# A change to a kernel

A Trainium2 kernel in raw Bass. Each change is traced through the code before it is run; then its result is given, and at the end why.

## The inputs

From the reference program:

~~~python
D_MODEL = 1024
BATCH = 1
SEQ = 128
DEPTH = 2
DEC_BATCH = 1
DEC_SEQ = 512
PAST_LEN = 128
GRID_W = 64
HEAD_DIM = 64
BLOCK = 128
ROPE_THETA = 10000.0
RET_HEADS = 4
RET_WIDTH = RET_HEADS * HEAD_DIM
GQA_HEADS = 4
GQA_KV_HEADS = 2
GQA_WIDTH = GQA_HEADS * HEAD_DIM
SSD_HEADS = 4
SSD_HEAD_DIM = 64
SSD_INNER = SSD_HEADS * SSD_HEAD_DIM
SSD_GROUPS = 2
SSD_STATE = 128
SSD_CONV = 3
SSD_CONV_DIM = SSD_INNER + 2 * SSD_GROUPS * SSD_STATE
SWA_HEADS = 4
SWA_KV_HEADS = 2
SWA_WIDTH = SWA_HEADS * HEAD_DIM
WINDOW = 128
MIX_WIDTH = RET_WIDTH + GQA_WIDTH + SSD_INNER + SWA_WIDTH
D_FF = -(-(8 * D_MODEL) // (3 * 256)) * 256
IN_SPLITS = (RET_WIDTH, RET_WIDTH, RET_WIDTH, RET_WIDTH,
             GQA_WIDTH, GQA_KV_HEADS * HEAD_DIM, GQA_KV_HEADS * HEAD_DIM,
             SSD_INNER, SSD_CONV_DIM, 2 * SSD_HEADS,
             SWA_WIDTH, SWA_KV_HEADS * HEAD_DIM, SWA_KV_HEADS * HEAD_DIM)
IN_WIDTH = sum(IN_SPLITS)
ALPHA = (2.0 * DEPTH) ** 0.25
~~~

The reference program's inputs, by name, type and shape:

~~~text
x_prompt: float32 [1, 128, 1024]
x_sample: float32 [1, 512, 1024]
cache_gqa_k: float32 [1, 2, 128, 2, 64]
cache_gqa_v: float32 [1, 2, 128, 2, 64]
cache_swa_k: float32 [1, 2, 128, 2, 64]
cache_swa_v: float32 [1, 2, 128, 2, 64]
state_ret: float32 [1, 2, 2, 4, 64, 64]
state_ssd: float32 [1, 2, 2, 4, 64, 128]
c: float32 [1, 1024]
c_ctx: float32 [1024]
ada_w: float32 [2, 1024, 6144]
ada_b: float32 [2, 6144]
w_in: float32 [2, 1024, 3080]
ret_decay: float32 [2, 2, 4]
ret_gn_g: float32 [2, 256]
gqa_q_norm: float32 [2, 64]
gqa_k_norm: float32 [2, 64]
ssd_conv_w: float32 [2, 3, 768]
ssd_conv_b: float32 [2, 768]
ssd_dt_bias: float32 [2, 2, 4]
ssd_a_log: float32 [2, 2, 4]
ssd_d: float32 [2, 4]
ssd_norm_g: float32 [2, 256]
swa_sink: float32 [2, 4]
w_out: float32 [2, 1024, 1024]
ln1_g: float32 [2, 1024]
ln1_b: float32 [2, 1024]
w_ffn_in: float32 [2, 1024, 5632]
w_ffn_out: float32 [2, 2816, 1024]
ln2_g: float32 [2, 1024]
ln2_b: float32 [2, 1024]
~~~

## The kernel

This version passes the check below. Parts that the changes do not touch are left out, as marked.

~~~python
from contextlib import ExitStack
import numpy as np
import concourse.bass as bass
from concourse import mybir
F32 = mybir.dt.float32
F32R = mybir.dt.float32r
ACT = mybir.ActivationFunctionType
ALU = mybir.AluOpType
AX = mybir.AxisListType.X
DM, DEPTH, HD, P = 1024, 2, 64, 128
CTX, LAT = 128, 512
TOK = CTX + LAT
NT = TOK // P
LT = LAT // P
CT = LT
KD = DM // P
HALF = TOK // 2
GRID_W = 64
# ... lines 19 to 22 left out
NMOD = 6 * DM // P
# ... lines 24 to 27 left out
IN_SLABS = [("x", [(1792, 2048)], False), ("b", [(2048, 2304)], False), ("c", [(2304, 2560)], False),
            ("z", [(1536, 1792), (2560, 2568)], True), ("wq", [(2568, 2824)], True), ("wkv", [(2824, 3080)], True),
            ("gq", [(1024, 1280)], True), ("gkv", [(1280, 1536)], True), ("rq", [(0, 256)], False),
# ... lines 31 to 37 stand in the diff
    GROUPS_BEFORE.append(GROUPS_BEFORE[-1] + (NT if _tok else 4))
K_OUT = NIN
K_FF = [K_OUT + KD]
K_DN = []
# ... lines 42 to 51 left out
CONST_COLS = _n
# ... lines 53 to 69 left out
    rows, cols = (n // GRID_W).astype(np.float32), (n % GRID_W).astype(np.float32)
# ... lines 71 to 80 left out
def build(nc, x_prompt, x_sample, cache_gqa_k, cache_gqa_v, cache_swa_k, cache_swa_v, state_ret, state_ssd,
# ... lines 82 to 89 left out
    def at(offset, name, cols, dt=F32, rows=P):
        assert name not in names and offset + cols * 4 <= room, (name, offset + cols * 4, room)
        names.add(name)
        return nc.alloc_sbuf_tensor_at(name, [rows, cols], dt, offset=offset)
    def fixed(name, cols, dt=F32, rows=P):
        nonlocal base
        t = at(base, name, cols, dt, rows)
        base += cols * 4 + 31 & ~31
        return t
    cst = fixed("cst", CONST_COLS)
    h_hi = fixed("h_hi", KD * TOK, F32R)[:].rearrange("p (k t) -> p k t", k=KD)
    h_lo = fixed("h_lo", KD * TOK, F32R)[:].rearrange("p (k t) -> p k t", k=KD)
# ... lines 102 to 110 stand in the diff
    norm_g = fixed("norm_g", 256)
    gn_g = fixed("gn_g", 256)
    ck = [fixed(f"ck{i}", P) for i in range(2)]
    s0 = fixed("s0", 256)[:].rearrange("p (r j e) -> p r j e", r=2, j=2)
    decay = fixed("decay", 12)
    dec = fixed("dec", 5 * 12)[:].rearrange("p (i n) -> p i n", i=5)
    kdec = fixed("kdec", 8)
    dec513 = fixed("dec513", 2)
# ... lines 119 to 121 left out
    sink = fixed("sink", 4)
    nsink = fixed("nsink", 4)
    arena = base
    def region(start):
        here = [arena + start]
        def put(name, cols, dt=F32, rows=P):
            t = at(here[0], name, cols, dt, rows)[:]
            here[0] += cols * 4 + 31 & ~31
            return t
        return put, here
# ... lines 132 to 138 left out
    PAD = TOK + 4
    CON = LAT + 2
    r1, at1 = region(after0)
    xbc_in = r1("xbc_in", 6 * PAD).rearrange("p (m t) -> p m t", m=6)
# ... lines 143 to 146 left out
    at_xb = at1[0] - arena
    xb = r1("xb", NT * 512).rearrange("p (t c) -> p t c", t=NT)
# ... lines 149 to 154 stand in the diff
    yi = r1("yi", 512)
    small = r1("small", 20 * 40).rearrange("p (i c) -> p i c", i=20)
    r2, _ = region(after0)
# ... lines 158 to 160 left out
    r2, _ = region(at_xb)
# ... lines 162 to 171 left out
    after3 = at3[0] - arena
# ... lines 173 to 183 left out
    r4b, _ = region(0)
    rsq = r4b("rsq", NT * 256).rearrange("p (t c) -> p t c", t=NT)
    rstat = r4b("rstat", 4 * 20).rearrange("p (i c) -> p i c", i=4)
    r4c, _ = region(0)
    toep_b = r4c("toep_b", GRID)
    r4d, _ = region(NT * 384 * 4 + 6 * P * 4)
# ... lines 190 to 192 left out
    r7, _ = region(after3 + 27136 + 512)
# ... lines 194 to 196 left out
    r8, _ = region(after0)
# ... lines 198 to 200 left out
    ln_at = x_at - 2 * DM * 4
    x = at(arena + x_at, "x", NT * DM)[:].rearrange("p (t d) -> p t d", t=NT)
    ln_gb = at(arena + ln_at, "ln_gb", 2 * DM)[:].rearrange("p (i d) -> p i d", i=2)
    r5, at5 = region(0)
    NP = max(FF_PARTS)
    a_hi = r5("a_hi", NP * TOK, F32R).rearrange("p (k t) -> p k t", k=NP)
    a_lo = r5("a_lo", NP * TOK, F32R).rearrange("p (k t) -> p k t", k=NP)
# ... lines 208 to 216 stand in the diff
    ln_r = r6("ln_r", 3 * NT).rearrange("p (i t) -> p i t", i=3)
    assert at6[0] - arena <= ln_at, (at6[0] - arena, ln_at)
# ... lines 219 to 221 left out
    ident, ones, upper, lower = k_("ident"), k_("ones"), k_("upper"), k_("lower")
    ps = ctx.enter_context(nc.psum_tensor("ps", [P, 8 * 512], F32))[:]
    bank = [ps[:, 512 * b:512 * (b + 1)] for b in range(8)]
    sems = {}
    def sem(name):
        sems[name] = ctx.enter_context(nc.semaphore(name))
        return sems[name]
    start_in = sem("start_in")
    params_in = sem("params_in")
    x_spilled = sem("x_spilled")
# ... lines 232 to 238 stand in the diff
    params_turned = sem("params_turned")
    params_ready = sem("params_ready")
    cond_ready = sem("cond_ready")
    mod_ready = sem("mod_ready")
# ... lines 243 to 248 left out
    conv_mid = sem("conv_mid")
# ... lines 250 to 275 left out
    mix_ready = sem("mix_ready")
# ... lines 277 to 291 left out
    ret_d = sem("ret_dve")
    ret_a = sem("ret_act")
# ... lines 294 to 302 left out
    back_done = sem("back_done")
    back_ready = sem("back_ready")
    back_turned = sem("back_turned")
    res_added = sem("res_added")
# ... lines 307 to 310 left out
    gate_done = sem("gate_done")
    up_done = sem("up_done")
    silu_ready = sem("silu_ready")
    act_ready = sem("act_ready")
    ahi_ready = sem("ahi_ready")
    alo_ready = sem("alo_ready")
    out_sent = sem("out_sent")
    dve_step = sem("dve_step")
    act_step = sem("act_step")
    pool_step = sem("pool_step")
# ... lines 321 to 337 stand in the diff
    nc.all_engine_barrier(sems_to_clear=range(numbers[0], numbers[-1] + 1))
    with nc.Block() as block:
        @block.sync
        def _(sp):
            n_param = [0]
            def param(out, in_):
                sp.dma_start(out, in_).then_inc(params_in, 16)
# ... lines 345 to 365 stand in the diff
            for h in range(4, 6):
                param(qk_gain[:, h * HD:(h + 1) * HD], lrow(gqa_k_norm).to_broadcast([P, HD]))
            param(norm_g[:], lrow(ssd_norm_g).to_broadcast([P, 256]))
# ... lines 369 to 378 left out
            for i, (kc, vc, v) in enumerate(((cache_swa_k, cache_swa_v, w_v), (cache_gqa_k, cache_gqa_v, g_v))):
                param(ck[i][:], kc[0, bass.ds(l, 1)].rearrange("l s h d -> s (l h d)"))
                param(v[:, 5, :], vc[0, bass.ds(l, 1)].rearrange("l s h d -> s (l h d)"))
            sr = state_ret[0].rearrange("l r (j g) d e -> g l d (r j) e", g=2)
# ... lines 383 to 409 stand in the diff
                    sp.dma_start(ln_gb[:, 0, :], lrow(ln1_g).to_broadcast([P, DM])).then_inc(ln_in[0], 16)
                    sp.dma_start(ln_gb[:, 1, :], lrow(ln1_b).to_broadcast([P, DM])).then_inc(ln_in[0], 16)
            up_v = w_ffn_in.rearrange("l (k p) (u c) -> p (l k) u c", p=P, u=2)
            dn_v = w_ffn_out.rearrange("l (k p) c -> p (l k) c", p=P)
            first_ff = 0
            for part, nf in enumerate(FF_PARTS):
                with sp.Fori(0, (nf) // 2) as pair:
                    i = pair * 2
                    for b in range(2):
                        sp.wait_ge(lo_ready, i + (K_FF[part] + b - 1))
                        dst = raw[b][:, 0:KD * 2 * P].rearrange("p (k u c) -> p k u c", k=KD, u=2)
                        for u in range(2):
# ... lines 422 to 427 stand in the diff
                    sp.dma_start(ln_gb[:, 1, :], lrow(ln2_b).to_broadcast([P, DM])).then_inc(ln_in[1], 16)
                with sp.Fori(0, (KD) // 2) as pair:
                    m = pair * 2
                    for b in range(2):
                        sp.wait_ge(lo_ready, m + (K_DN[part] + b - 1))
                        sp.dma_start(slab(raw[b], nf, P),
                                     dn_v[:, bass.ds(l * NFF + first_ff, nf), bass.ds(m * P + b * P, P)]
# ... lines 435 to 441 stand in the diff
                elif any(K_FF[i] <= q < K_DN[i] for i in range(len(FF_PARTS))):
                    total += 32
# ... lines 444 to 455 left out
        def slab_read(eng, k):
            if k < NIN:
                return eng.wait_ge(in_done, GROUPS_BEFORE[k + 1])
            if k < K_FF[0]:
                return eng.wait_ge(back_done, 2 * (k - K_OUT + 1) + START)
# ... lines 461 to 478 left out
        def split_lo(eng, k, i=None):
            n, b = slab_size(k), k % 2
            eng.wait_ge(hi_ready, k + 1 if i is None else i + (k + 1))
            eng.tensor_tensor(w_lo[b][:, 0:n], raw[b][:, 0:n], w_hi[b][:, 0:n].bitcast(F32),
                              ALU.subtract).then_inc(lo_ready, 1)
# ... lines 484 to 495 left out
        NI = len(items)
        @block.tensor
        def _(pe):
            freed = {}
            def take(b, by, value):
                if b in freed:
                    pe.wait_ge(*freed[b])
# ... lines 503 to 520 stand in the diff
                for k in range(KD):
                    i = n * KD + k
# ... lines 523 to 526 left out
                    pe.transpose(bank[6 + k % 2][:, 0:P], source(CT, k), ident).then_inc(fm_turned, 1)
# ... lines 528 to 531 left out
            def three(out, a_h, a_l, b_h, b_l, first, last):
                pe.matmul(out, a_h, b_h, start=first, stop=False)
                pe.matmul(out, a_h, b_l, start=False, stop=False)
                return pe.matmul(out, a_l, b_h, start=False, stop=last)
            def project(k):
# ... lines 537 to 539 left out
                pe.wait_ge(lo_ready, k + 1)
# ... lines 541 to 552 left out
                else:
                    for m in range(2):
                        for n in range(2):
                            take(g % 4, in_out, g + 1)
                            for q in range(KD):
                                cols, mc = slice(n * HALF, (n + 1) * HALF), slice(m * P, (m + 1) * P)
# ... lines 559 to 561 left out
                            g += 1
# ... lines 563 to 568 stand in the diff
            for m in range(4):
                take(4 + m, st_ready, m + 1)
# ... lines 571 to 665 left out
                    masked = [(tiles.index(o), m) for o, m in ((t - 1, "before"), (t + 1, "after"))
                              if name == "w" and t != CT and o in tiles]
# ... lines 668 to 754 left out
            mixes = [mix_r, mix_g, mix_s, mix_w]
# ... lines 756 to 778 stand in the diff
            pe.wait_ge(h_ready, 3 * KD)
            first_ff = 0
            for part, nf in enumerate(FF_PARTS):
                k0 = K_FF[part]
                with pe.Fori(0, (nf) // 2) as pair:
                    i = pair * 2
                    for b in range(2):
                        wh = w_hi[b][:, 0:KD * 2 * P].rearrange("p (k u c) -> p k u c", k=KD, u=2)
                        wl = w_lo[b][:, 0:KD * 2 * P].rearrange("p (k u c) -> p k u c", k=KD, u=2)
                        pe.wait_ge(lo_ready, i + (k0 + b + 1))
                        f = first_ff + b
                        for u in range(2):
                            for half in range(2):
                                pe.wait_ge(silu_ready if u == 0 else act_ready, i * 2 + (2 * f + 1 + half))
                                for q in range(KD):
                                    cols = slice(half * HALF, (half + 1) * HALF)
# ... lines 795 to 803 stand in the diff
                return ac.activation(out, in_, func, **kw)
# ... lines 805 to 815 stand in the diff
                    i, b = n * KD + k, k % 2
# ... lines 817 to 819 left out
                    if shift is None:
                        act(hmid[:, b, 0:LAT], bank[4 + b])
                        act(hmid[:, b, LAT:TOK], bank[6 + b][:, 0:P]).then_inc(fm_mid, 1)
                    else:
                        act(hmid[:, b, 0:LAT], bank[4 + b], ACT.Identity,
# ... lines 825 to 830 stand in the diff
            tok_out = {"z": None, "wq": w_qk[:, :, 0:256], "gq": g_qk[:, :, 0:256], "rv": r_v, "rg": r_g}
            def leave(k):
                name, _, tok = IN_SLABS[k]
# ... lines 834 to 852 left out
                for m in range(2):
                    for half in range(2):
                        b = bank[g % 4]
                        ac.wait_ge(in_done, g + 1)
                        if name in ("rq", "rk"):
                            dst = (rqT if name == "rq" else rkT)[:, m, half * HALF:(half + 1) * HALF]
# ... lines 859 to 867 left out
                        g += 1
# ... lines 869 to 880 stand in the diff
                        act(xbc[:, m, 0:CON + P], xbc[:, m, 0:CON + P], ACT.Silu).then_inc(conv_out, 1)
                    act(small[:, 9, 0:8], a_log[:], ACT.Exp)
                    ac.wait_ge(sp_d, 1)
                    act(small[:, 3, :], small[:, 2, :], ACT.Exp, scale=-1.0).then_inc(sp_a, 1)
                if k == 4:
                    ac.wait_ge(sp_d, 2)
                    act(small[:, 5, :], small[:, 4, :], ACT.Ln).then_inc(sp_a, 1)
            ac.wait_ge(decays_dve, 1)
            for n, i in enumerate((10, 11, 12)):
                act(small[:, 13 + n, :], small[:, i, :], ACT.Exp).then_inc(decays_act, 1)
            for n in range(2 * NT):
# ... lines 892 to 894 left out
                act(seg, bank[1 + n % 2], ACT.Exp).then_inc(seg_exp, 1)
# ... lines 896 to 963 left out
            def come_back(n, k0, gate):
                def one(i, j, k):
# ... lines 966 to 972 left out
                    act(gates[:, b:b + 1, :] if i is not None else gates[:, b, :], tile).then_inc(gates_ready, 1)
                    ready = n * KD + j + 1
                    ac.wait_ge(gates_ready, ready if i is None else i + ready)
                    for half in range(2):
                        need = 2 * (n * KD + j) + half + 1
                        ac.wait_ge(back_done, need + START if i is None else i * 2 + (need + START))
# ... lines 979 to 981 left out
                        else:
                            act(back[:, b, HALF:LAT], src[:, 0:LAT - HALF], ACT.Copy, scale=gates[:, b, 0:1])
# ... lines 984 to 989 stand in the diff
                        one(i, j, k0 + j)
                for j in range(KD - 2, KD):
                    one(None, j, k0 + j)
            def layer_norm(n):
                ac.wait_ge(ln_d, 2 * n + 1)
                act(ln_r[:, 1, :], ln_r[:, 0, :], ACT.Ln).then_inc(ln_a, 1)
                ac.wait_ge(ln_a, 3 * n + 1)
                act(ln_r[:, 1, :], ln_r[:, 1, :], ACT.Exp, scale=-0.5).then_inc(ln_a, 1)
                ac.wait_ge(ln_d, 2 * n + 2)
                for t in range(NT):
                    last = act(x[:, t, :], x[:, t, :], ACT.Identity, scale=ln_r[:, 1, t:t + 1],
                               bias=ln_r[:, 2, t:t + 1])
# ... lines 1002 to 1007 stand in the diff
                def one(i, j, k):
                    if i is None:
# ... lines 1010 to 1015 left out
                    for half in range(2):
                        cols = slice(half * HALF, (half + 1) * HALF)
                        ac.wait_ge(gate_done, at_(2 * f + half + 1))
                        act(sg[:, b, cols], bank[half][:, 0:HALF], ACT.Silu).then_inc(silu_ready, 1)
# ... lines 1020 to 1032 left out
        def _(ve):
            steps = [0]
            def step(ins):
                steps[0] += 1
                ins.then_inc(dve_step, 1)
                ve.wait_ge(dve_step, steps[0])
            def tt(out, a, b, op=ALU.mult):
                return ve.tensor_tensor(out, a, b, op)
            def ts(out, a, s1, s2, op0, op1=ALU.bypass):
                return ve.tensor_scalar(out, a, s1, s2, op0, op1)
            def wide(ap, n):
                return ap.unsqueeze(len(ap.shape)).to_broadcast(list(ap.shape) + [n])
# ... lines 1045 to 1069 stand in the diff
                    i, b = n * KD + k, k % 2
                    ve.wait_ge(fm_mid, i + 1)
                    step(ve.tensor_copy(h_hi[:, k, :], hmid[:, b, :]))
# ... lines 1073 to 1089 stand in the diff
                    step(tt(z.rearrange("p (t c) -> p t c", c=8), dt_in.rearrange("p (t c) -> p t c", c=8),
                            dt_bias[:].unsqueeze(1).to_broadcast([P, NT, 8]), ALU.add))
                    ve.scalar_tensor_tensor(az, z, -1.0, z, ALU.mult, ALU.max).then_inc(sp_d, 1)
                if k == 4:
                    ve.wait_ge(sp_a, 1)
                    ts(u, t_, 1.0, None, ALU.add).then_inc(sp_d, 1)
                    ve.wait_ge(sp_d, 2)
                if k == 5:
# ... lines 1098 to 1103 left out
                    step(ve.scalar_tensor_tensor(small[:, 8, :], z, 0.0, small[:, 6, :], ALU.max, ALU.add))
                    ve.scalar_tensor_tensor(small[:, 0, :].rearrange("p (t c) -> p t c", c=8),
# ... lines 1106 to 1111 stand in the diff
                               bank[4 + m].rearrange("p (t c) -> p t c", t=LT)).then_inc(st_ready, 1)
            ve.wait_ge(ssd_turned, 5)
# ... lines 1114 to 1124 left out
            tt(small[:, 12, :], small[:, 11, :], small[:, 10, :], ALU.subtract).then_inc(decays_dve, 1)
# ... lines 1126 to 1141 left out
            for t in range(NT):
# ... lines 1143 to 1159 left out
                if t < CT:
# ... lines 1161 to 1163 left out
                    tt(mix_s[:, t, :], mix_s[:, t, :], yi[:, 256:512], ALU.add).then_inc(y_out, 1)
# ... lines 1165 to 1172 left out
            ts(small[:, 16, 0:NT], small[:, 16, 0:NT], 1.0 / 256, 1e-6, ALU.mult, ALU.add).then_inc(ssd_gated, 1)
            ve.wait_ge(rms_act, 2)
            step(tt(mix_s, mix_s, wide(small[:, 18, 0:NT], 256)))
# ... lines 1176 to 1187 stand in the diff
            for kind in range(2):
                for j in range(3):
                    ve.wait_ge(qk_turned, 4 * kind + j + 1)
                    ve.tensor_copy(qkT[:, j, 0:LAT], bank[4 + j]).then_inc(qk_ready, 1)
                ve.wait_ge(qk_turned, 4 * kind + 4)
                ve.tensor_copy(qkT[:, :, LAT:TOK], bank[7][:, 0:3 * P].rearrange("p (j t) -> p j t", j=3))
                ve.tensor_copy(qkT[:, 2, TOK:TOK + P], bank[7][:, 3 * P:4 * P]).then_inc(qk_ready, 1)
# ... lines 1195 to 1296 left out
            def layer_norm(n, added):
# ... lines 1298 to 1314 left out
                for t in range(NT):
                    tt(x[:, t, :], x[:, t, :], ln_gb[:, 1, :], ALU.add).then_inc(ln_out, 1)
# ... lines 1317 to 1321 left out
            for part, nf in enumerate(FF_PARTS):
                def one(i, j, k):
# ... lines 1324 to 1327 left out
                    for half in range(2):
                        cols = slice(half * HALF, (half + 1) * HALF)
                        ve.wait_ge(silu_ready, at_(2 * f + half + 3))
                        ve.wait_ge(up_done, at_(2 * f + half + 1 + START))
                        tt(act_[:, b, cols], sg[:, b, cols], bank[2 + half][:, 0:HALF]).then_inc(act_ready, 1)
                    ve.wait_ge(act_ready, at_(2 * f + 4))
                    hi, lo = ((a[:, j, :] if i is None else a[:, bass.ds(i + j, 1), :].rearrange("p o t -> p (o t)"))
                              for a in (a_hi, a_lo))
# ... lines 1336 to 1348 stand in the diff
        @block.gpsimd
        def _(po):
            steps = [0]
            def step(ins):
                steps[0] += 1
                ins.then_inc(pool_step, 1)
                po.wait_ge(pool_step, steps[0])
            def tt(out, a, b, op=ALU.mult):
                return po.tensor_tensor(out, a, b, op)
            def wide(ap, n):
                return ap.unsqueeze(len(ap.shape)).to_broadcast(list(ap.shape) + [n])
# ... lines 1360 to 1426 left out
        def _(sp):
            sp.dma_start(y_sample[0].rearrange("(t p) d -> p t d", p=P), x[:, 0:LT, :]).then_inc(y_sent, 16)
            sp.dma_start(y_prompt[0], x[:, CT, :]).then_inc(y_sent, 16)
            sp.wait_ge(y_sent, 32)
# ... lines 1431 to 1448 left out
~~~

## The check

Each version is built for the chip and then run in the instruction-level simulator with its race detector on. The run must end, and the outputs must be finite and agree with the reference within bounds. A version can fail by a data race, a semaphore race, a deadlock, NaN or inf, wrong values, a read of memory that it has not written, or a refusal by the build. The simulator fills memory that was never written with NaN and refuses most reads of bytes that still belong to an earlier tile.

## Change 1, to the kernel above

~~~diff
--- before.py
+++ after.py
@@ -31,7 +31,9 @@
             ("rk", [(256, 512)], False), ("rv", [(512, 768)], True), ("rg", [(768, 1024)], True)]
 NIN = len(IN_SLABS)
 FF_PARTS = [8, 8, 6]
-NADA = NMOD // 2
+ADA_FIRST = KD
+ADA_IN = 3 * KD // 2
+ADA_GATE = KD // 2
 RAW_COLS = KD * 264
 GROUPS_BEFORE = [0]
 for _, _, _tok in IN_SLABS:
@@ -102,9 +104,10 @@
     raw = [fixed(f"raw{i}", RAW_COLS)[:] for i in range(2)]
     w_hi = [fixed(f"w_hi{i}", RAW_COLS, F32R)[:] for i in range(2)]
     w_lo = [fixed(f"w_lo{i}", RAW_COLS, F32R)[:] for i in range(2)]
-    prow = fixed("prow", P, rows=88)
-    pcol = fixed("pcol", 88)
+    prow = fixed("prow", P, rows=72)
+    pcol = fixed("pcol", 72)
     cond = fixed("cond", 16)
+    mod_next = fixed("mod_next", 2 * KD * 2)[:].rearrange("p (m c) -> p m c", c=2)
     gates = fixed("gates", 4)[:].rearrange("p (b c) -> p b c", b=2)
     mod = fixed("mod", NMOD * 2)[:].rearrange("p (m c) -> p m c", c=2)
     qk_gain = fixed("qk_gain", 384)
@@ -149,6 +152,7 @@
     hst = r1("hst", 2 * LT * 256).rearrange("p (r s c) -> p r s c", r=2, s=LT)
     dam = r1("dam", 2 * 512).rearrange("p (b c) -> p b c", b=2)
     seg = r1("seg", 512)
+    ada_in_slot = [at(arena + o, f"ada_in_slot{i}", KD * 256)[:] for i, o in enumerate((70144, 78336))]
     at_sm = at1[0] - arena
     sm = r1("sm", 512).rearrange("p (r c) -> p r c", r=2)
     pr = r1("pr", 2 * 512).rearrange("p (r c) -> p r c", r=2)
@@ -208,9 +212,11 @@
     sg = r5("sg", 2 * TOK).rearrange("p (b t) -> p b t", b=2)
     act_ = r5("act_", 2 * TOK).rearrange("p (b t) -> p b t", b=2)
     assert at5[0] - arena <= ln_at
+    ada_ff_slot = at(at5[0] + 2 * TOK * 4, "ada_ff_slot", KD * 256)[:]
     back = r5("back", 2 * TOK).rearrange("p (b t) -> p b t", b=2)
-    r6, at6 = region(after3)
-    assert at5[0] <= at6[0]
+    r6, at6 = region(ln_at - (2 * TOK + NT * 12 + NT * 2 + 3 * NT) * 4 - 128 & ~31)
+    assert at5[0] + KD * 256 * 4 <= at6[0] and arena + after3 <= at6[0], (at5[0] - arena, at6[0] - arena)
+    first_slab = [at(arena + i * KD * 256 * 4, f"first_slab{i}", KD * 256)[:] for i in range(ADA_FIRST)]
     hmid = r6("hmid", 2 * TOK).rearrange("p (b t) -> p b t", b=2)
     ln_st = r6("ln_st", NT * 12).rearrange("p (t c) -> p t c", t=NT)
     ln_mv = r6("ln_mv", NT * 2).rearrange("p (t c) -> p t c", t=NT)
@@ -232,7 +238,9 @@
     x_back = sem("x_back")
     ln_in = [sem("ln1_in"), sem("ln2_in")]
     raw_in = [sem("raw_in0"), sem("raw_in1")]
+    ada_in = [sem("ada_in0"), sem("ada_in1"), sem("ada_in_ff")]
     ada_used = sem("ada_used")
+    prow_in = sem("prow_in")
     hi_ready = sem("hi_ready")
     lo_ready = sem("lo_ready")
     sst_sent = sem("sst_sent")
@@ -321,17 +329,51 @@
     y_sent = sem("y_sent")
     numbers = sorted(s.num for s in sems.values())
     assert numbers[-1] - numbers[0] == len(numbers) - 1
+    crow = prow[0:16, :]
+    ada_v = ada_w.rearrange("l (k p) c -> p (l k) c", p=P)
     with nc.Block() as block:
         @block.sync
         def _(sp):
-            sp.dma_start(cst[:], consts).then_inc(start_in, 16)
+            sp.dma_start(cst[:, 0:P], consts[:, 0:P]).then_inc(prow_in, 16)
+            sp.dma_start(prow[0:8, :], c[0].rearrange("(k p) -> k p", p=P)).then_inc(prow_in, 16)
+            sp.dma_start(prow[8:16, :], c_ctx.rearrange("(k p) -> k p", p=P)).then_inc(prow_in, 16)
+            for i in range(ADA_FIRST):
+                sp.dma_start(first_slab[i].rearrange("p (k c) -> p k c", k=KD),
+                             ada_v[:, 0:KD, i * 256:(i + 1) * 256]).then_inc(ada_in[0], 16)
             sp.dma_start(x[:, 0:LT, :], x_sample[0].rearrange("(t p) d -> p t d", p=P)).then_inc(start_in, 16)
             sp.dma_start(x[:, CT, :], x_prompt[0]).then_inc(start_in, 16)
+            sp.dma_start(cst[:, P:CONST_COLS], consts[:, P:CONST_COLS]).then_inc(start_in, 16)
             sp.wait_ge(start_in, 48)
+        @block.tensor
+        def _(pe):
+            pe.wait_ge(prow_in, 48)
+            pe.transpose(bank[5][:, 0:16], crow, ident[0:16, 0:16]).then_inc(params_turned, 1)
+            pe.wait_ge(cond_ready, 1)
+            pe.wait_ge(ada_in[0], 16 * ADA_FIRST)
+            for i in range(ADA_FIRST):
+                w = first_slab[i].rearrange("p (k c) -> p k c", k=KD)
+                for mm in range(2):
+                    m = 2 * i + mm
+                    for k in range(KD):
+                        last = pe.matmul(bank[6][:, 2 * m:2 * m + 2], w[:, k, mm * P:(mm + 1) * P],
+                                         cond[:, k:16:KD], start=k == 0, stop=k == KD - 1)
+            last.then_inc(ada_used, 1)
+        @block.scalar
+        def _(ac):
+            ac.wait_ge(params_turned, 1)
+            ac.activation(cond[:], bank[5][:, 0:16], ACT.Silu).then_inc(cond_ready, 1)
+        @block.vector
+        def _(ve):
+            ve.wait_ge(ada_used, 1)
+            ve.tensor_copy(mod_next, bank[6][:, 0:4 * KD].rearrange("p (m c) -> p m c", c=2)).then_inc(mod_ready, 1)
+            ve.wait_ge(mod_ready, 1)
     def slab(t, nk, cols):
         return t[:, 0:nk * cols].rearrange("p (k c) -> p k c", k=nk)
     START = 1
-    PARAM_DMAS = 26
+    NEXT = DEPTH - 1
+    assert DEPTH == 2
+    ADA_BESIDE = [ADA_IN, ADA_IN + ADA_GATE, ADA_IN + ADA_GATE + KD // 2]
+    PARAM_DMAS = 21
     SENDS = 5
     layer_loop = nc.Fori(0, DEPTH)
     l = layer_loop.__enter__()
@@ -345,21 +387,31 @@
                 n_param[0] += 1
             def lrow(a):
                 return a[bass.ds(l, 1), :]
-            param(prow[0:8, :], c[0].rearrange("(k p) -> k p", p=P))
-            param(prow[8:16, :], c_ctx.rearrange("(k p) -> k p", p=P))
-            param(prow[16:64, :], ada_b.rearrange("l (k p) -> (l k) p", p=P)[bass.ds(l * NMOD, NMOD), :])
-            param(prow[64:82, :], ssd_conv_w.rearrange("l k (m p) -> (l k m) p", p=P)[bass.ds(l * 18, 18), :])
-            param(prow[82:88, :], ssd_conv_b.rearrange("l (m p) -> (l m) p", p=P)[bass.ds(l * 6, 6), :])
-            ada_v = ada_w.rearrange("l (k p) c -> p (l k) c", p=P)
-            def load(s, out, in_, owner, value, first=True):
-                if value > 0 and first:
-                    sp.wait_ge(owner, value)
-                sp.dma_start(out, in_).then_inc(raw_in[s % 2], 16)
-            def load_ada(s):
-                load(s, slab(raw[s % 2], KD, 256), ada_v[:, bass.ds(l * KD, KD), s * 256:(s + 1) * 256],
-                     ada_used, s - 1)
-            load_ada(0)
-            load_ada(1)
+            def load(k, out, in_, first=True):
+                if k >= 2 and first:
+                    sp.wait_ge(lo_ready, k - 1)
+                sp.dma_start(out, in_).then_inc(raw_in[k % 2], 16)
+            in_v = w_in.rearrange("l (k p) c -> p (l k) c", p=P)
+            def load_in(k):
+                parts = IN_SLABS[k][1]
+                at_col, width = 0, sum(b - a for a, b in parts)
+                for n, (a, b) in enumerate(parts):
+                    load(k, slab(raw[k % 2], KD, width)[:, :, at_col:at_col + b - a],
+                         in_v[:, bass.ds(l * KD, KD), a:b], first=n == 0)
+                    at_col += b - a
+            def load_ada(a):
+                if a >= 2:
+                    sp.wait_ge(ada_used, a - 1)
+                m = 2 * KD + 2 * a
+                sp.dma_start(slab(ada_in_slot[a % 2], KD, 256),
+                             ada_v[:, bass.ds(l * KD, KD), m * P:(m + 2) * P]).then_inc(ada_in[a % 2], 16)
+            def turned_param(out, in_):
+                sp.dma_start(out, in_).then_inc(prow_in, 16)
+            turned_param(prow[0:48, :], ada_b.rearrange("l (k p) -> (l k) p", p=P)[bass.ds(l * NMOD, NMOD), :])
+            turned_param(prow[48:66, :], ssd_conv_w.rearrange("l k (m p) -> (l k m) p", p=P)[bass.ds(l * 18, 18), :])
+            turned_param(prow[66:72, :], ssd_conv_b.rearrange("l (m p) -> (l m) p", p=P)[bass.ds(l * 6, 6), :])
+            load_in(0)
+            load_in(1)
             sp.dma_start(x_hold, x.rearrange("p t d -> p (t d)")).then_inc(x_spilled, 16)
             for h in range(4):
                 param(qk_gain[:, h * HD:(h + 1) * HD], lrow(gqa_q_norm).to_broadcast([P, HD]))
@@ -383,27 +435,23 @@
             for g in range(2):
                 param(s0[g * HD:(g + 1) * HD], sr[g, bass.ds(l, 1)].rearrange("l d n e -> d (l n) e"))
             assert n_param[0] == PARAM_DMAS, n_param
-            for s in range(2, NADA):
-                load_ada(s)
-            in_v = w_in.rearrange("l (k p) c -> p (l k) c", p=P)
-            for k, (_, parts, _tok) in enumerate(IN_SLABS):
-                s, at_col, width = NADA + k, 0, sum(b - a for a, b in parts)
-                for n, (a, b) in enumerate(parts):
-                    load(s, slab(raw[s % 2], KD, width)[:, :, at_col:at_col + b - a],
-                         in_v[:, bass.ds(l * KD, KD), a:b], lo_ready if k >= 2 else ada_used,
-                         k - 1 if k >= 2 else s - 1, first=n == 0)
-                    at_col += b - a
-                if k == 2:
+            for k in range(NIN):
+                if k >= 2:
+                    load_in(k)
+                if k == 0:
                     sp.wait_ge(x_spilled, 16)
                     sp.wait_ge(h_ready, KD)
+                if k == 2:
                     sp.dma_start(hrow.rearrange("p (r g n) -> p r g n", r=2, g=2),
                                  state_ssd[0, bass.ds(l, 1)].rearrange("l r (g h) p n -> (l h p) r g n", g=2)
                                  ).then_inc(ssd_rows, 16)
+                if k == 8:
+                    sp.wait_ge(mix_ready, 1)
+                load_ada(k)
             out_v = w_out.rearrange("l (k p) c -> p (l k) c", p=P)
             for m in range(KD):
                 k = K_OUT + m
-                load(NADA + k, slab(raw[k % 2], KD, P), out_v[:, bass.ds(l * KD, KD), m * P:(m + 1) * P],
-                     lo_ready, k - 1)
+                load(k, slab(raw[k % 2], KD, P), out_v[:, bass.ds(l * KD, KD), m * P:(m + 1) * P])
                 if m == 1:
                     sp.wait_ge(h_ready, 2 * KD)
                     sp.dma_start(x.rearrange("p t d -> p (t d)"), x_hold).then_inc(x_back, 16)
@@ -422,6 +470,17 @@
                             sp.dma_start(dst[:, :, u, :],
                                          up_v[:, bass.ds(l * KD, KD), u, bass.ds(i * P + (first_ff + b) * P, P)]
                                          ).then_inc(raw_in[b], 16)
+                    sp.wait_ge(ada_used, pair + ADA_BESIDE[part])
+                    if part == 0:
+                        rows, col = bass.ds(l * KD, KD), bass.ds(i * P + 5 * KD * P, 256)
+                    else:
+                        rows, col = slice(NEXT * KD, (NEXT + 1) * KD), bass.ds(i * P + (part - 1) * KD * P, 256)
+                    sp.dma_start(slab(ada_ff_slot, KD, 256), ada_v[:, rows, col]).then_inc(ada_in[2], 16)
+                if part == 2:
+                    sp.wait_ge(ada_used, ADA_BESIDE[part] + nf // 2)
+                    sp.dma_start(slab(ada_ff_slot, KD, 256),
+                                 ada_v[:, NEXT * KD:(NEXT + 1) * KD, 2 * KD * P - 256:2 * KD * P]
+                                 ).then_inc(ada_in[2], 16)
                 if part == 0:
                     sp.wait_ge(ln_out, NT)
                     sp.dma_start(ln_gb[:, 0, :], lrow(ln2_g).to_broadcast([P, DM])).then_inc(ln_in[1], 16)
@@ -435,7 +494,7 @@
                                      ).then_inc(raw_in[b], 16)
                 first_ff += nf
         def raw_count(k):
-            total = 16 * (NADA // 2)
+            total = 0
             for q in range(k % 2, k + 1, 2):
                 if q < NIN:
                     total += 16 * len(IN_SLABS[q][1])
@@ -503,18 +562,14 @@
                 freed[b] = (by, value)
             pe.sem_inc(back_done, START)
             pe.sem_inc(up_done, START)
-            pe.wait_ge(params_in, 16 * PARAM_DMAS)
-            take(4, params_ready, 1)
-            pe.transpose(bank[4][:, 0:88], prow[:], ident[0:88, 0:88]).then_inc(params_turned, 1)
-            pe.wait_ge(cond_ready, 1)
-            take(5, mod_ready, 1)
-            for s in range(NADA):
-                pe.wait_ge(raw_in[s % 2], 16 * (s // 2 + 1))
-                w = slab(raw[s % 2], KD, 256)
+            pe.wait_ge(prow_in, 48)
+            take(3, params_ready, 1)
+            pe.transpose(bank[3][:, 0:72], prow[:], ident[0:72, 0:72]).then_inc(params_turned, 1)
+            def modulate(slot):
+                w = slab(slot, KD, 256)
                 for mm in range(2):
-                    m = 2 * s + mm
                     for k in range(KD):
-                        last = pe.matmul(bank[5][:, 2 * m:2 * m + 2], w[:, k, mm * P:(mm + 1) * P],
+                        last = pe.matmul(bank[6][:, 2 * mm:2 * mm + 2], w[:, k, mm * P:(mm + 1) * P],
                                          cond[:, k:16:KD], start=k == 0, stop=k == KD - 1)
                 last.then_inc(ada_used, 1)
             def to_features(n, source):
@@ -563,6 +618,9 @@
             def project_all(ks):
                 for k in ks:
                     project(k)
+                    pe.wait_ge(ada_in[k % 2], 16 * (k // 2 + 1))
+                    take(6, mod_ready, k + 2)
+                    modulate(ada_in_slot[k % 2])
             project_all(range(0, 8))
             pe.wait_ge(conv_out, 4)
             pe.wait_ge(ssd_rows, 16)
@@ -756,23 +814,42 @@
             pe.wait_ge(mix_ready, 4)
             to_features(1, lambda t, k: mixes[k // 2][:, t, (k % 2) * P:(k % 2 + 1) * P])
             pe.wait_ge(h_ready, 2 * KD)
-            def back_product(n, k0, nk, src_h, src_l):
-                with pe.Fori(0, (KD) // 2) as pair:
+            def back_product(n, k0, nk, src_h, src_l, last_operand=None):
+                def group(i, j, half):
+                    b = j % 2
+                    wh, wl = slab(w_hi[b], nk, P), slab(w_lo[b], nk, P)
+                    if half == 0:
+                        pe.wait_ge(lo_ready, k0 + j + 1 if i is None else i + (k0 + j + 1))
+                    cols = slice(half * HALF, (half + 1) * HALF)
+                    for q in range(nk):
+                        if last_operand and i is None and j == half == 0 and q == nk - 1:
+                            pe.wait_ge(*last_operand)
+                        last = three(bank[2 * b + half][:, 0:HALF], wh[:, q, :], wl[:, q, :],
+                                     src_h[:, q, cols], src_l[:, q, cols], q == 0, q == nk - 1)
+                    last.then_inc(back_done, 1)
+                def turn_back(i, j):
+                    ready, free = 2 * (n * KD + j + 1), n * KD + j + START
+                    pe.wait_ge(back_ready, ready if i is None else i * 2 + ready)
+                    pe.wait_ge(res_added, free if i is None else i + free)
+                    for t in range(LT):
+                        pe.transpose(bank[4][:, t * P:(t + 1) * P], back[:, j % 2, t * P:(t + 1) * P], ident)
+                    pe.transpose(bank[5][:, 0:P], back[:, j % 2, LAT:TOK], ident).then_inc(back_turned, 1)
+                group(None, 0, 0)
+                group(None, 0, 1)
+                if n == len(FF_PARTS):
+                    pe.wait_ge(ada_in[2], 16 * (ADA_GATE + ADA_FIRST))
+                    pe.wait_ge(mod_ready, ADA_IN + ADA_GATE + ADA_FIRST + 1)
+                    modulate(ada_ff_slot)
+                with pe.Fori(0, KD // 2 - 1) as pair:
                     i = pair * 2
-                    for b in range(2):
-                        wh, wl = slab(w_hi[b], nk, P), slab(w_lo[b], nk, P)
-                        pe.wait_ge(lo_ready, i + (k0 + b + 1))
-                        for half in range(2):
-                            cols = slice(half * HALF, (half + 1) * HALF)
-                            for q in range(nk):
-                                last = three(bank[2 * b + half][:, 0:HALF], wh[:, q, :], wl[:, q, :],
-                                             src_h[:, q, cols], src_l[:, q, cols], q == 0, q == nk - 1)
-                            last.then_inc(back_done, 1)
-                        pe.wait_ge(back_ready, i * 2 + 2 * (n * KD + b + 1))
-                        pe.wait_ge(res_added, i + (n * KD + b + START))
-                        for t in range(LT):
-                            pe.transpose(bank[4][:, t * P:(t + 1) * P], back[:, b, t * P:(t + 1) * P], ident)
-                        pe.transpose(bank[5][:, 0:P], back[:, b, LAT:TOK], ident).then_inc(back_turned, 1)
+                    for j in (1, 2):
+                        group(i, j, 0)
+                        turn_back(i, j - 1)
+                        group(i, j, 1)
+                group(None, KD - 1, 0)
+                turn_back(None, KD - 2)
+                group(None, KD - 1, 1)
+                turn_back(None, KD - 1)
             back_product(0, K_OUT, KD, h_hi, h_lo)
             pe.wait_ge(ln_out, NT)
             to_features(2, x_tile)
@@ -795,9 +872,12 @@
                                     last = three(bank[2 * u + half][:, 0:HALF], wh[:, q, u, :], wl[:, q, u, :],
                                                  h_hi[:, q, cols], h_lo[:, q, cols], q == 0, q == KD - 1)
                                 last.then_inc(gate_done if u == 0 else up_done, 1)
+                    pe.wait_ge(ada_in[2], pair * 16 + 16 * (ADA_BESIDE[part] - ADA_IN + 1))
+                    pe.wait_ge(mod_ready, pair + (ADA_BESIDE[part] + (1 if part == 0 else 2)))
+                    modulate(ada_ff_slot)
                 first_ff += nf
-                pe.wait_ge(alo_ready, first_ff)
-                back_product(part + 1, K_DN[part], nf, a_hi, a_lo)
+                pe.wait_ge(alo_ready, first_ff - 1)
+                back_product(part + 1, K_DN[part], nf, a_hi, a_lo, (alo_ready, first_ff))
         @block.scalar
         def _(ac):
             def act(out, in_, func=ACT.Copy, **kw):
@@ -805,11 +885,6 @@
             def send(out, in_):
                 ac.dma_start(out, in_).then_inc(out_sent, 16)
             ac.sem_inc(silu_ready, 2)
-            ac.wait_ge(params_ready, 1)
-            act(cond[:], pcol[:, 0:16], ACT.Silu).then_inc(cond_ready, 1)
-            act(dec[:, 0, :], decay[:], ACT.Exp).then_inc(ret_a, 1)
-            ac.wait_ge(ret_d, 1)
-            act(dec[:, 2, :], dec[:, 1, :], ACT.Ln).then_inc(ret_a, 1)
             split_hi(ac, 0)
             def middle(n, shift, scale):
                 for k in range(KD):
@@ -825,6 +900,11 @@
                             scale=mod[:, scale + k, 0:1], bias=mod[:, shift + k, 0:1])
                         act(hmid[:, b, LAT:TOK], bank[6 + b][:, 0:P], ACT.Identity,
                             scale=mod[:, scale + k, 1:2], bias=mod[:, shift + k, 1:2]).then_inc(fm_mid, 1)
+            def log_gamma():
+                ac.wait_ge(params_in, 16 * PARAM_DMAS)
+                act(dec[:, 0, :], decay[:], ACT.Exp).then_inc(ret_a, 1)
+                ac.wait_ge(ret_d, 1)
+                act(dec[:, 2, :], dec[:, 1, :], ACT.Ln).then_inc(ret_a, 1)
             ac.wait_ge(mod_ready, 1)
             middle(0, 0, KD)
             ac.wait_ge(x_spilled, 16)
@@ -869,12 +949,14 @@
             for k in range(8):
                 split_hi(ac, k + 1)
                 leave(k)
+                if k == 0:
+                    log_gamma()
                 if k == 2:
                     ac.wait_ge(pool_pads, 1)
                     ac.wait_ge(in_out, GROUPS_BEFORE[3])
                     for m in range(6):
                         act(xbc[:, m, 0:CON + P], xbc_in[:, m, 1:CON + P + 1], ACT.Identity,
-                            scale=pcol[:, 64 + 6 + m:64 + 7 + m], bias=pcol[:, 82 + m:83 + m]).then_inc(conv_mid, 1)
+                            scale=pcol[:, 48 + 6 + m:48 + 7 + m], bias=pcol[:, 66 + m:67 + m]).then_inc(conv_mid, 1)
                 if k == 3:
                     for m in range(6):
                         ac.wait_ge(conv_acc, m + 1)
@@ -984,6 +1066,7 @@
                             last = act(back[:, b, LAT:TOK], src[:, LAT - HALF:HALF], ACT.Copy, scale=gates[:, b, 1:2])
                         last.then_inc(back_ready, 1)
                 slab_read(ac, k0 - 1)
+                ac.wait_ge(mod_ready, 1 + KD // 2 if n == 0 else 2 + ADA_IN + ADA_GATE)
                 with ac.Fori(0, (KD - 2) // 2) as pair:
                     i = pair * 2
                     for j in range(2):
@@ -1002,6 +1085,7 @@
                 last.then_inc(ln_a, 1)
             come_back(0, K_OUT, 16)
             layer_norm(0)
+            ac.wait_ge(mod_ready, 1 + ADA_IN)
             middle(2, 24, 32)
             first_ff = 0
             for part, nf in enumerate(FF_PARTS):
@@ -1045,25 +1129,11 @@
             ve.sem_inc(res_added, START)
             ve.sem_inc(act_ready, 2)
             ve.wait_ge(params_turned, 1)
-            ve.tensor_copy(pcol[:], bank[4][:, 0:88]).then_inc(params_ready, 1)
-            ve.wait_ge(ret_a, 1)
-            ts(dec[:, 1, :], dec[:, 0, :], -1.0, 1.0, ALU.mult, ALU.add).then_inc(ret_d, 1)
-            ve.wait_ge(ret_d, 1)
-            step(ts(dec[:, 3, :], dec[:, 1, :], -1.0, None, ALU.add))
-            step(tt(dec[:, 3, :], dec[:, 3, :], dec[:, 0, :], ALU.add))
-            step(ve.reciprocal(dec[:, 4, :], dec[:, 1, :]))
-            step(tt(dec[:, 3, :], dec[:, 3, :], dec[:, 4, :]))
-            ve.wait_ge(ret_a, 2)
-            step(tt(dec[:, 3, :], dec[:, 2, :], dec[:, 3, :], ALU.subtract))
-            ts(dec[:, 4, :], dec[:, 3, :], -1.0, None, ALU.mult)
-            ts(dec513[:], dec[:, 3, 10:12], LAT + 1.0, None, ALU.mult)
-            ts(nsink[:], sink[:], -1.0, None, ALU.mult).then_inc(ret_d, 1)
-            for b in range(2):
-                ve.wait_ge(raw_in[b], 16 * (NADA // 2))
-            ve.wait_ge(ada_used, NADA)
-            step(tt(mod, bank[5][:, 0:2 * NMOD].rearrange("p (m c) -> p m c", c=2), wide(pcol[:, 16:64], 2), ALU.add))
-            ts(mod[:, 8:16, :], mod[:, 8:16, :], 1.0, None, ALU.add)
-            ts(mod[:, 32:40, :], mod[:, 32:40, :], 1.0, None, ALU.add).then_inc(mod_ready, 1)
+            ve.tensor_copy(pcol[:], bank[3][:, 0:72]).then_inc(params_ready, 1)
+            ve.wait_ge(params_ready, 1)
+            ts(pcol[:, 8:16], pcol[:, 8:16], 1.0, None, ALU.add)
+            step(ts(pcol[:, 32:40], pcol[:, 32:40], 1.0, None, ALU.add))
+            tt(mod[:, 0:16, :], mod_next, wide(pcol[:, 0:16], 2), ALU.add).then_inc(mod_ready, 1)
             split_lo(ve, 0)
             def split_h(n):
                 for k in range(KD):
@@ -1073,17 +1143,39 @@
                     tt(h_lo[:, k, :], hmid[:, b, :], h_hi[:, k, :].bitcast(F32), ALU.subtract).then_inc(h_ready, 1)
             split_h(0)
             ve.wait_ge(x_spilled, 16)
+            def log_gamma():
+                ve.wait_ge(ret_a, 1)
+                ts(dec[:, 1, :], dec[:, 0, :], -1.0, 1.0, ALU.mult, ALU.add).then_inc(ret_d, 1)
+                ve.wait_ge(ret_d, 1)
+                step(ts(dec[:, 3, :], dec[:, 1, :], -1.0, None, ALU.add))
+                step(tt(dec[:, 3, :], dec[:, 3, :], dec[:, 0, :], ALU.add))
+                step(ve.reciprocal(dec[:, 4, :], dec[:, 1, :]))
+                step(tt(dec[:, 3, :], dec[:, 3, :], dec[:, 4, :]))
+                ve.wait_ge(ret_a, 2)
+                step(tt(dec[:, 3, :], dec[:, 2, :], dec[:, 3, :], ALU.subtract))
+                ts(dec[:, 4, :], dec[:, 3, :], -1.0, None, ALU.mult)
+                ts(dec513[:], dec[:, 3, 10:12], LAT + 1.0, None, ALU.mult)
+                ts(nsink[:], sink[:], -1.0, None, ALU.mult).then_inc(ret_d, 1)
+            def modulated(a):
+                m = 2 * KD + 2 * a
+                ve.wait_ge(ada_used, a + 1)
+                tt(mod[:, m:m + 2, :], bank[6][:, 0:4].rearrange("p (m c) -> p m c", c=2),
+                   wide(pcol[:, m:m + 2], 2), ALU.add).then_inc(mod_ready, 1)
             z, az, t_, u, ln_u = (small[:, i, :] for i in (1, 2, 3, 4, 5))
             for k in range(8):
                 split_lo(ve, k + 1)
+                if k > 0:
+                    modulated(k - 1)
+                if k == 0:
+                    log_gamma()
                 if k == 2:
                     ve.wait_ge(pool_pads, 1)
                     for m in range(6):
                         ve.wait_ge(conv_mid, m + 1)
                         acc = xbc[:, m, 0:CON + P]
-                        step(ve.scalar_tensor_tensor(acc, xbc_in[:, m, 0:CON + P], pcol[:, 64 + m:65 + m], acc,
+                        step(ve.scalar_tensor_tensor(acc, xbc_in[:, m, 0:CON + P], pcol[:, 48 + m:49 + m], acc,
                                                      ALU.mult, ALU.add))
-                        ve.scalar_tensor_tensor(acc, xbc_in[:, m, 2:CON + P + 2], pcol[:, 76 + m:77 + m], acc,
+                        ve.scalar_tensor_tensor(acc, xbc_in[:, m, 2:CON + P + 2], pcol[:, 60 + m:61 + m], acc,
                                                 ALU.mult, ALU.add).then_inc(conv_acc, 1)
                 if k == 3:
                     ve.wait_ge(in_out, GROUPS_BEFORE[4])
@@ -1106,6 +1198,7 @@
                                             small[:, 8, :].rearrange("p (t c) -> p t c", c=8), -1.0,
                                             small[:, 9, 0:8].unsqueeze(1).to_broadcast([P, NT, 8]),
                                             ALU.mult, ALU.mult).then_inc(dt_ready, 1)
+            modulated(7)
             for m in range(4):
                 ve.wait_ge(ssd_turned, m + 1)
                 ve.tensor_copy(xb[:, 0:LT, m * P:(m + 1) * P],
@@ -1176,12 +1269,15 @@
             tt(mix_s, mix_s, norm_g[:].unsqueeze(1).to_broadcast([P, NT, 256])).then_inc(mix_ready, 1)
             for k in range(8, NIN):
                 split_lo(ve, k + 1)
+                if k > 8:
+                    modulated(k - 1)
                 if k == 8:
                     flat = g_qk.rearrange("p t c -> p (t c)").rearrange("p (n d) -> p n d", d=HD)
                     step(tt(gsq, g_qk, g_qk))
                     step(ve.tensor_reduce(g_st[:, 0, :], gsq.rearrange("p t c -> p (t c)").rearrange(
                         "p (n d) -> p n d", d=HD), AX, ALU.add))
                     ts(g_st[:, 0, :], g_st[:, 0, :], 1.0 / HD, 1e-6, ALU.mult, ALU.add).then_inc(g_rms, 1)
+            modulated(NIN - 1)
             ve.wait_ge(g_rms, 3)
             step(tt(flat, flat, wide(g_st[:, 2, :], HD)))
             tt(g_qk, g_qk, qk_gain[:].unsqueeze(1).to_broadcast([P, NT, 384])).then_inc(g_normed, 1)
@@ -1336,13 +1432,30 @@
                     ts(hi, act_[:, b, :], 1.0, None, ALU.mult).then_inc(ahi_ready, 1)
                     ve.wait_ge(ahi_ready, f + 1 if i is None else i + (f + 1))
                     tt(lo, act_[:, b, :], hi.bitcast(F32), ALU.subtract).then_inc(alo_ready, 1)
+                def modulated(pair, m):
+                    used = ADA_BESIDE[part] + 1
+                    ve.wait_ge(ada_used, pair + used if m is None else m // 2 + used)
+                    col = bass.ds(pair * 2, 2) if m is None else slice(m, m + 2)
+                    dst = mod[:, 5 * KD:6 * KD, :] if part == 0 else mod_next[:, (part - 1) * KD:part * KD, :]
+                    ts(dst[:, col, :], bank[6][:, 0:4].rearrange("p (m c) -> p m c", c=2), 1.0, None, ALU.mult
+                       ).then_inc(mod_ready, 1)
                 with ve.Fori(0, (nf - 2) // 2) as pair:
                     i = pair * 2
                     for j in range(2):
                         one(i, j, K_FF[part] + j)
+                    modulated(pair, None)
                 for j in range(nf - 2, nf):
                     one(None, j, K_FF[part] + j)
+                modulated(None, nf - 2)
+                if part == 0:
+                    ve.wait_ge(mod_ready, 1 + ADA_IN + ADA_GATE)
+                    tt(mod[:, 5 * KD:6 * KD, :], mod[:, 5 * KD:6 * KD, :], wide(pcol[:, 5 * KD:6 * KD], 2), ALU.add
+                       ).then_inc(mod_ready, 1)
                 first_ff += nf
+                if part == 2:
+                    ve.wait_ge(ada_used, ADA_IN + ADA_GATE + ADA_FIRST)
+                    ve.tensor_copy(mod_next[:, 2 * KD - 2:2 * KD, :], bank[6][:, 0:4].rearrange(
+                        "p (m c) -> p m c", c=2)).then_inc(mod_ready, 1)
                 add_back(part + 1, K_DN[part], ALPHA if part == 0 else 1.0)
             layer_norm(1, KD * (1 + len(FF_PARTS)))
             ve.wait_ge(ln_out, 2 * NT)
~~~

### Trace

1. The diff in order.
 - Constants: NADA goes; ADA_FIRST=8, ADA_IN=12, ADA_GATE=4 arrive.
 - prow/pcol shrink to 72; `mod_next` [P,16,2] is new.
 - New arena tiles: `ada_in_slot` at 70144 and 78336, `ada_ff_slot`, `first_slab`; `hmid` and its neighbours move.
 - Semaphores `ada_in[0..2]` and `prow_in`.
 - Pre-loop block: cond and the first 8 modulation slabs, banks 5 and 6.
 - SP: params 26 to 21, `load_ada` beside the input loads, and `ada_ff_slot` loads beside the FFN loads.
 - PE: transpose in bank 3, `modulate` in bank 6, a reordered `back_product`, a later alo_ready wait.
 - ACT: log_gamma moved, new mod_ready waits, pcol indices 48 and 66.
 - DVE: pcol biases, `modulated`, the `mod_next` writes.

2. Pre-loop block. prow_in gets three DMAs, so 48 means all landed. The transpose turns 16 rows into bank 5[:,0:16], ACT writes cond, and PE waits cond_ready 1 and ada_in[0] 128 (8×16). m runs 0..15 and fills bank 6 columns 0:32. Each group runs start to stop before the next; a start clears bits, not data, and no closed group is added to again. DVE copies 4*KD=32 columns to mod_next. `numbers` is formed after all the names, so the loop's barrier clears them. Whether ident lies in cst[:,0:P] is in left-out lines.

3. Space. r5 holds 20480+20480+5120+5120=51200 bytes; back ends at 56320, where ada_ff_slot begins, ending at 64512. The second assert puts hmid at or above that and above after3. hmid ends below ln_at. So ln_at is at least about 70 KB and x_at at least 78 KB, while first_slab ends at 65536: x loads beside it without overlap. ada_in_slot may overlap hmid and x, but `load_ada(0)` follows waits on x_spilled 16 and h_ready 8, which close both. Its overlap with SSD tiles cannot be summed; load 8 waits mix_ready 1, and PE has used slabs 6 and 7 before its SSD work.

4. Parameters. The removed params are 5, 26−5=21. prow rows are 48+18+6=72, and the pcol taps 48+m, 54+m, 60+m and bias 66+m match. ACT waits params_in 336 in log_gamma; DVE then waits ret_a 1, and every later lo_ready carries that to PE and SP. The first pcol `ts` has no wait of its own, but the next is stepped; the Trainium skill describes the Vector queue as strict FIFO, so the later completion covers the earlier one.

5. Counters of the input phase. mod_ready starts at 1; modulated(0..11) gives 2..13. PE takes bank 6 with value k+2: k=0 gives 2, k=7 gives 9, k=11 gives 13. Could SP stop at ada_used? load_ada(2) wants 1, after modulate(0), which needs load_in(0) and slot 0, both issued earlier. load_ada(8) waits mix_ready 1, while load_in(9) stands behind it; printed DVE code raises mix_ready before split_lo(9), so no cycle shows. ACT's gate wait is 5, slabs 0..3, chunks 16..23. middle(2) wants 13. All match.

6. Counters of the FFN. Part 0: SP waits 12,13,14,15 and loads chunks 40..47; PE waits mod_ready 13..16; DVE raises 14..17, waits 17, adds the bias, 18. ACT wants 2+12+4=18. Part 1: PE 18..21, DVE to 22. Part 2: three pairs, PE 22..24, DVE to 25. The extra slab waits ada_used 23, PE waits ada_in[2] 16×12=192 (4+4+3+1 loads) and mod_ready 25, DVE waits ada_used 24. Does the extra SP wait block the down slabs that ACT and DVE need? PE's last pair needs silu and act of the previous f, which are produced earlier, and no down slab, so it reaches ada_used 23. No deadlock.

7. Bank reuse inside the new back_product. group(2,0) writes bank 0; turn_back(0), run in j=1, waited back_ready for both halves of j=0. group(3,0) writes bank 2 after turn_back(1). Closed. Banks 4 and 5 still wait res_added.

8. Entry to back_product after an FFN part. The old line `pe.wait_ge(alo_ready, first_ff)` stood before everything. The new line is `alo_ready, first_ff - 1`, with `(alo_ready, first_ff)` applied only at half 0, q == nk-1. Part 0, nf=8: the wait is 7, then q=0..6 run with start at q==0 into bank[0]. Who last used bank 0? Gate half 0 of f=7, read by ACT `act(sg[:, b, cols], bank[half][:, 0:HALF], ACT.Silu).then_inc(silu_ready, 1)`. Has PE waited for that read?

9. Candidates. For f=7 the gate groups wait silu_ready 15 and 16; with the initial 2 that is 13 and 14 silus, namely f=6. The up groups wait act_ready 15 and 16, again f=6. modulate waits mod_ready 16, raised by DVE after pair 2, f=5. alo_ready 7 is f=6. group(None,0,0) waits lo_ready K_DN[0]+1. DVE's split in `one` must sit in the left-out head, since after the alo line the printed body ends. On ACT the split's place is not printed, but the silu loop follows the left-out lines directly, and the next left-out run must hold the part's loop. If it precedes silu there too, lo_ready covers only f=6's silu. Besides these only PE's `ada_in[2]` wait before `modulate` stands between, and that load follows no silu of f=7.

10. Does the later alo_ready 8 help? It follows silu f=7 through act_, but comes only before q=7, after seven rounds of writes to bank 0. Bank 1 is written after it and is covered. The likely timing is benign, as the up groups and modulate run meanwhile, yet PE program order creates no edge to ACT. The Trainium skill (PSUM page) says a TensorE write with a ScalarE read of one bank × quadrant collides unless guarded. Parts 1 and 2 have the same shape.

11. Remaining places. mod_next writes in parts 1 and 2 cover 0..7, 8..13 and 14..15. The ada_ff_slot loads follow lo_ready values of the output projection, past the mixers. Finite values look right.

12. Weighing. Modulation counts and slots agree throughout. The one opening is bank 0 at the entry to the down product: ACT's silu read of the last gate half against PE's new start matmul, with the wait that ordered them weakened to first_ff−1. It is met in layer 0, part 0, on every schedule as an unordered pair, unless ACT's unprinted split follows its silu. A data race is forecast.

Verdict before the run: it fails with a data race (chance of passing: 32 in 100).

### Result

The version failed with a data race.

~~~text
PsumBankConflict: PSUM bank conflict (core 0): PE WRITE(ps) and the earlier Activation READ(ps) both use PSUM bank 0, partitions 0-31, and nothing orders them: the earlier instruction is Activation instruction #321 and engine PE is only synchronized with Activation instructions through #320.
Prior Instruction I-6299 : ACT Activation wait:S[gate_done]>=15 out=[dt.float32@sg_134_set+640:[[1280, 128], [1, 320]]] in=[dt.float32@ps_set:[[4096, 128], [1, 320]], 0, 1, 0] func=ActivationFunctionType.Silu  update:S[silu_ready]++1
Current Instruction I-4381 :  PE Matmult wait:S[lo_ready]>=29 out=[dt.float32@ps_set:[[4096, 128], [1, 320]]] in=[dt.float32r@a_hi_132_set:[[5120, 128], [1, 320]], dt.float32r@w_hi0_54_set:[[2112, 128], [1, 128]]] start_tensor_calc=True stop_tensor_calc=False tile_size=(128, 128) tile_position=(0, 0) 
~~~

## Trying a fix

Step 8 found it. Activation READ #321, waiting `gate_done` >= 15, is half 0's silu of f=7 (2*7+0+1); `PE` reaches only #320 at its first down `Matmult` (`lo_ready` >= 29). That silu is the 15th, so with the initial 2 it makes `silu_ready` 17; parts 1 and 2 need 33 and 45.

~~~diff
--- before.py
+++ after.py
@@ -878,4 +878,5 @@
                 first_ff += nf
                 pe.wait_ge(alo_ready, first_ff - 1)
+                pe.wait_ge(silu_ready, 2 * first_ff + 1)
                 back_product(part + 1, K_DN[part], nf, a_hi, a_lo, (alo_ready, first_ff))
         @block.scalar
~~~

`first_ff` is 8, 16 and 22 here, so the wait covers the last silu read of bank 0 in every part. Bank 1 and the DVE reads of banks 2 and 3 stay behind `alo_ready` at `first_ff`. The silu needs only gate work already issued, so no cycle shows, and ACT alone adds the later counts in order. What remains is a fault hidden in parts 1 and 2 or layer 1; their printed counts agree. Chance of passing: 84 in 100.

The patched version passed the check.

The run confirms that the added `silu_ready` wait closes the reported pair and that no second fault shows in the later parts or layer 1; it was not run on a chip. The patch cures the fault. It gives up only starting q=0 before that silu has ended; the overlap with the last `alo_ready` step stays. "The silu needs only gate work already issued" says too little. By the message, the ACT work behind `lo_ready` 29 ends before this silu, so ACT's split of the first down slab stands ahead of it and the silu also waits for that slab's load. In part 2 that load stands behind SP's wait for `ada_used` 23, which PE's last `modulate` of the gate and up loop raises before the added wait, so this closes no cycle. The lines that place the split are left out.

## Why change 1 failed

Deciding rule (the message, and the PSUM page of the Trainium skill): accesses by two engines to one bank × quadrant must be ordered. Before the change, `pe.wait_ge(alo_ready, first_ff)` stood before any down-product matmul. The lo part is made from `act_`, and `act_` needs both silus, so this operand wait also protected banks 0 and 1.

On a chip, overlap raises PSUM_COLLISION and corrupts data, and a late silu would read overwritten values. The up groups and `modulate` between them make that unlikely in time, but nothing forbids it.

The trace in hindsight. The forecast was right, and for the reported cause. Steps 8 to 10 decided it, and they hold.

Step 9 rested on left-out lines for the place of ACT's split. The message settles that against a split after the silu: what PE had waited for brings it one Activation instruction short of the read. Step 2's ident columns and step 3's overlap with SSD tiles rested on left-out lines too; the patched version passes without touching either, which settles them for the simulator only.

To carry over. When a wait for an operand is moved later in an accumulation group, list what else it ordered, especially another engine's last read of the PSUM bank the group's first matmul overwrites. Check that the remaining waits reach that exact read.
